# RWKV-style token mixing with windowed pooling and a feed-forward block

A Trainium2 kernel in Tile, and a series of changes to it. Each change is traced through the code, then its result is given.

The kernel handles 256 tokens of width 2048. Most weights are loaded on the sync queue into `raw`, split by ScalarE and VectorE into high and low F32R parts, and multiplied into PSUM as three products. The input products are Python generators in `queue`; `fill` and `finish` interleave their steps with the recurrent part, which runs over four chunks of 64 tokens. PSUM is divided into three `mm` banks and five `rw` banks, and most tags of `rp` and `act` have one slot, so a tile gets its slot only after the last reader of the tile before it. Tile derives waits from these accesses; after `rctx.close()` the rest of the output products and the feed-forward part reuse the space.

## The inputs

The reference program's inputs, by name, type and shape:

~~~text
x: float32 [1, 256, 2048]
p: float32 [1, 1, 256, 256]
attn_norm: float32 [1, 2048]
w_in: float32 [1, 2048, 4384]
mu_shift: float32 [1, 3360]
w_vres_dn: float32 [0, 2048, 32]
mu_vres: float32 [0, 32]
v0: float32 [0, 1024]
v_up: float32 [0, 32, 1024]
pool_w: float32 [1, 4, 256, 256]
pool_scale: float32 [1, 1024]
w0: float32 [1, 1024]
w_up: float32 [1, 64, 1024]
a0: float32 [1, 1024]
a_up: float32 [1, 64, 1024]
g_up: float32 [1, 160, 1024]
k_k: float32 [1, 1024]
k_a: float32 [1, 1024]
r_k: float32 [1, 16, 64]
gn_g: float32 [1, 1024]
gn_b: float32 [1, 1024]
w_out: float32 [1, 2048, 2048]
mlp_norm: float32 [1, 2048]
w_ffn_up: float32 [1, 2048, 8192]
w_ffn_down: float32 [1, 8192, 2048]
ple_norm: float32 [1, 2048]
w_ple_gate: float32 [1, 2048, 2048]
w_ple_proj: float32 [1, 256, 2048]
final_norm: float32 [2048]
~~~

## The kernel

This version passes the check below. Parts that the changes do not touch are left out, as marked.

~~~python
import math
from contextlib import ExitStack
import concourse.bass as bass
import concourse.tile as tile
from concourse import mybir
from concourse._compat import with_exitstack
from concourse.masks import make_block_diagonal, make_identity, make_upper_triangular
F32 = mybir.dt.float32
F32R = mybir.dt.float32r
AF = mybir.ActivationFunctionType
ALU = mybir.AluOpType
AX = mybir.AxisListType
PSUM = bass.MemoryType.PSUM
T = 256
D = 2048
NK = D // 128
FF = 8192
NORM_EPS = 1e-6
GN_EPS = 64e-5
WDEC = math.exp(-0.5)
WINDOWS = (2, 4, 8, 16)
NSPLIT = 2
PARAM_COLS = {}
# ... lines 24 to 32 left out
NPAR = _o
# ... lines 34 to 53 left out
):
    nc = tc.nc
    const = ctx.enter_context(tc.tile_pool(name="const", bufs=1))
    wp = ctx.enter_context(tc.tile_pool(name="wp", bufs=3))
    act = ctx.enter_context(tc.tile_pool(name="act", bufs=1))
    psm = ctx.enter_context(tc.tile_pool(name="psm", bufs=3, space=PSUM))
    rctx = ctx.enter_context(ExitStack())
    psr = rctx.enter_context(tc.tile_pool(name="psr", bufs=5, space=PSUM))
    mc = rctx.enter_context(tc.tile_pool(name="mc", bufs=1))
    more = []
    def mm_bank(name):
        if more:
            turns["mm"] += 1
            if turns["mm"] % 4 == 0:
                return more[0].tile([128, 512], F32, tag="mmx", name=name)
        return psm.tile([128, 512], F32, tag="mm", name=name)
    def rw_bank(name):
        return psr.tile([128, 512], F32, tag="rw", name=name)
    par_sb = const.tile([128, NPAR], F32, name="par_sb")
# ... lines 73 to 76 left out
    eps_n = const.tile([128, 1], F32, name="eps_n")
    warm = const.tile([128, 1], F32, name="warm")
# ... lines 79 to 81 left out
    eps_g = const.tile([128, 1], F32, name="eps_g")
    nc.vector.memset(eps_g, GN_EPS)
    ident = const.tile([128, 128], F32, name="ident")
    make_identity(nc, ident)
    ones = const.tile([128, 128], F32, name="ones")
    nc.vector.memset(ones, 1.0)
    cmask = mc.tile([128, 128], F32, name="cmask")
    rmask = mc.tile([128, T], F32, name="rmask")
    states = [mc.tile([128, 2, 4, 64], F32, name=f"state{i}") for i in range(2)]
    make_block_diagonal(nc, cmask, 64)
    cen = mc.tile([128, 128], F32, name="cen")
    nc.vector.scalar_tensor_tensor(cen, cmask, -1.0 / 64.0, ident, op0=ALU.mult, op1=ALU.add)
    jsel = mc.tile([128, 46], F32, name="jsel")
# ... lines 95 to 99 left out
    cmask1 = mc.tile([128, 128], F32, name="cmask1")
# ... lines 101 to 104 left out
    edge = mc.tile([128, 4, 16], F32, name="edge")
# ... lines 106 to 109 left out
    def make_bands():
        wband = mc.tile([128, 4, 272], F32, tag="wband", name="wband")
# ... lines 112 to 121 left out
    omu = mc.tile([128, m1 - m0], F32, name="omu")
    nc.vector.tensor_scalar(omu, par_sb[:, m0:m1], -1.0, 1.0, op0=ALU.mult, op1=ALU.add)
    oka = mc.tile([128, 8], F32, name="oka")
# ... lines 125 to 128 left out
    def ring(tag, dt, name):
        if extra:
            turns[tag] += 1
            if turns[tag] % 4 == 0:
                return extra[0].tile([128, 1024], dt, tag=f"{tag}x", name=name)
        return wp.tile([128, 1024], dt, tag=tag, name=name)
    def load_raw(src, n, name):
        raw = ring("raw", F32, f"raw_{name}")
        nc.sync.dma_start(raw[:, 0:n], src)
        return raw
    def split_w(raw, name):
        wh, wl = ring("wh", F32R, f"wh_{name}"), ring("wl", F32R, f"wl_{name}")
        with tc.high_priority(20000):
            for a in range(2):
                nc.scalar.activation(wh[:, a * 512 : (a + 1) * 512], raw[:, a * 512 : (a + 1) * 512], AF.Copy)
            nc.vector.tensor_tensor(wl, raw, wh.bitcast(F32), op=ALU.subtract)
        return [(t_h, t_l) for t_h, t_l in zip((wh[:, 0:512], wh[:, 512:1024]), (wl[:, 0:512], wl[:, 512:1024]))]
    def split_sb(h_ap, l_ap, src_ap):
        nc.scalar.activation(h_ap, src_ap, AF.Copy)
        nc.vector.tensor_tensor(l_ap, src_ap, h_ap.bitcast(F32), op=ALU.subtract)
    def prod_cols(banks, tiles, wh, wl, ah, al, first, last, ct0=0):
        for ct, c0 in enumerate(tiles, ct0):
            o = banks[ct // 2][:, (ct % 2) * T : (ct % 2 + 1) * T]
            w_h, w_l = wh[:, c0 : c0 + 128], wl[:, c0 : c0 + 128]
            nc.tensor.matmul(o, w_h, ah, start=first and ct % 2 == 0, stop=False, skip_group_check=True)
            nc.tensor.matmul(o, w_h, al, start=False, stop=False, skip_group_check=True)
            nc.tensor.matmul(o, w_l, ah, start=False, stop=last, skip_group_check=True)
    def prod_toks(banks, wh, wl, ah, al, first, last, tts=(0, 1), n=512):
        for tt in tts:
            a_h, a_l = ah[:, tt * 128 : (tt + 1) * 128], al[:, tt * 128 : (tt + 1) * 128]
            o = banks[tt][:, 0:n]
            nc.tensor.matmul(o, a_h, wh[:, 0:n], start=first, stop=False)
            nc.tensor.matmul(o, a_h, wl[:, 0:n], start=False, stop=False)
            nc.tensor.matmul(o, a_l, wh[:, 0:n], start=False, stop=last)
    def gemm_cols(src, acts, name, consume, hooks=()):
        banks = [mm_bank(f"{name}_b{i}") for i in range(2)]
        nkp = src.shape[0]
        hooks = dict(hooks)
        parts = []
        for kp in range(nkp):
            if kp in hooks:
                hooks[kp]()
            raw = load_raw(src[kp].rearrange("p a n -> p (a n)"), 1024, f"{name}_{kp}")
            for a, (wh, wl) in enumerate(split_w(raw, f"{name}_{kp}")):
                parts.append((kp * 2 + a, wh, wl))
            if kp == 0:
                continue
            groups = [parts] if kp == 1 else [[p_] for p_ in parts]
            for group in groups:
                for half in range(2):
                    for k, wh, wl in group:
                        ah, al = acts(k)
                        for ct in (2 * half, 2 * half + 1):
                            prod_cols(banks[half : half + 1], (ct * 128,), wh, wl, ah, al, k == 0, k == 2 * nkp - 1, ct % 2)
                            yield 0.36
            parts = []
        consume(banks)
    def gemm_toks(src, acts, name, consume, kps=None, hooks=(), banks=None, begin=True, end=True):
        banks = [mm_bank(f"{name}_b{i}") for i in range(2)] if banks is None else banks
        kps = list(range(src.shape[0])) if kps is None else kps
        hooks = dict(hooks)
        for i, kp in enumerate(kps):
            if kp in hooks:
                hooks[kp]()
            raw = load_raw(src[kp].rearrange("p a n -> p (a n)"), 1024, f"{name}_{kp}")
            ws = split_w(raw, f"{name}_{kp}")
            order_ = [(a, tt) for a in range(2) for tt in range(2)]
            if i == 0:
                order_.sort(key=lambda at: at[1])
            for a, tt in order_:
                k = kp * 2 + a
                a_ = acts(k)
                ah, al = a_ if isinstance(a_, tuple) else (a_[:, 0, :], a_[:, 1, :])
                prod_toks(banks, *ws[a], ah, al, begin and i + a == 0, end and i == len(kps) - 1 and a == 1, (tt,))
                yield 0.68
        if end:
            consume(banks)
# ... lines 206 to 214 left out
    def advance():
# ... lines 216 to 219 left out
        except StopIteration:
            queue.pop(0)
            return 0.0
    def fill(us):
        while us > 0 and queue:
            us -= advance()
    def finish(gen):
        while any(g is gen for g in queue):
            advance()
    def queued(gen):
        queue.append(gen)
        return gen
    def run(gen):
        for _ in gen:
            pass
    def a8(slot, name, dt=F32):
        return act.tile([128, 2048], dt, tag=f"a{slot}", name=name)
    def rms_stat(srcs, name):
        s4 = const.tile([128, 2, 2], F32, tag="s4", bufs=2, name=f"s4_{name}")
        for tt in range(2):
            for hf in range(2):
                junk = fp.tile([128, 1024], F32, tag="t", bufs=2, name=f"junk_{name}{tt}{hf}")
# ... lines 242 to 244 left out
        ss = const.tile([128, 2], F32, tag="ss", bufs=2, name=f"ss_{name}")
        nc.vector.tensor_tensor(ss, s4[:, :, 0], s4[:, :, 1], op=ALU.add)
        return ss
    def rms_inv(ss, name):
        rs = const.tile([128, 2], F32, tag="rs", bufs=2, name=f"rs_{name}")
# ... lines 250 to 257 left out
    rp = rctx.enter_context(tc.tile_pool(name="rp", bufs=1))
    def e4(tag):
        return rp.tile([128, 4, T], F32, tag=tag, name=f"{tag}_t")
    hsel = mc.tile([128, 128], F32, name="hsel")
# ... lines 262 to 264 left out
    qmask = mc.tile([128, 8, 32], F32, name="qmask")
# ... lines 266 to 271 left out
    def flat(t_):
        return t_.rearrange("p a t -> p (a t)")
# ... lines 274 to 282 left out
    xq = [rp.tile([128, 2, 4, T], F32, tag="AR", bufs=2, name=f"xq{i}") for i in range(2)]
# ... lines 284 to 289 left out
    def squares(q):
        xr_ = xq[q // 2][:, q % 2]
        sq = rp.tile([128, 4, T], F32, tag=f"q{q}", name=f"sqx{q}")
# ... lines 293 to 296 left out
    def load_wag(tag, k0, n, eng=nc.sync):
        wr = rp.tile([128, n, 288], F32, tag=tag, name=f"wag{k0}")
        eng.dma_start(wr, w_wag[:, k0 : k0 + n, :])
        return [wr[:, i, :] for i in range(n)]
    def wag_prod(k):
        for tt in range(2):
# ... lines 303 to 305 left out
            )
    def load_wags(eng, *parts):
        for tg, k0, n in parts:
            wr.update(zip(range(k0, k0 + n), load_wag(tg, k0, n, eng)))
# ... lines 310 to 335 left out
    rs1 = const.tile([128, 2], F32, tag="rs", bufs=2, name="rs_n1")
    with tc.high_priority(30000):
        nc.scalar.activation(rs1, sbank[:, 0:2], AF.Sqrt, bias=eps_n, scale=1.0 / D)
        nc.vector.reciprocal(rs1, rs1)
        s_bc = mc.tile([128, 4, 272], F32, tag="wband", name="s_bc")[:, 0, 0:T]
        s_ps = rw_bank("s_ps")[:, 0:T]
        dgs = rp.tile([128, 2, 128], F32, tag="gu", name="dgs")
# ... lines 343 to 347 left out
    for k in range(14, NK):
        wag_prod(k)
    def normed(*groups):
        with tc.high_priority(20000):
            xs, hs = [], []
# ... lines 353 to 364 left out
    zf = mc.tile([128, 3, T], F32, name="zf")
    zwa, zg, zg2 = zf[:, 0], zf[:, 1], zf[0:64, 2]
    def wag_out():
        wagS = rp.tile([128, 576], F32, tag="SC", bufs=2, name="wagS")
# ... lines 369 to 384 left out
        nc.scalar.activation(zf[32:64, 2, :], zf[0:32, 2, :], AF.Copy)
    def z_product(i, tag, mu_name, gi, hooks=()):
        box = []
        def consume(banks):
            dst = e4(tag)
            for p in range(4):
                c = PARAM_COLS[mu_name] - m0 + 4 * gi + p
                with tc.high_priority(30000):
                    shift_evac(dst[:, p, :], banks[p // 2][:, p % 2 * T : (p % 2 + 1) * T], col(mu_name, 4 * gi + p), omu[:, c : c + 1])
            box.append(dst)
        return box, queued(gemm_cols(w_in[i + gi], hT, f"{tag}{gi}", consume, hooks))
    def pair_tile(tag, name, **kw):
        t_ = rp.tile([128, 2, 512], F32R, tag=tag, name=name, **kw)
        return t_[:, 0, :], t_[:, 1, :]
    def head_sums(src, name, pieces):
        b = rw_bank(name)
        n = T // pieces
        for q in range(pieces):
            for p in range(4):
                nc.tensor.matmul(
                    b[p * 32 : (p + 1) * 32, 0:n], jsel[:, 14 - 2 * q : 46 - 2 * q], src[:, p, q * n : (q + 1) * n],
                    start=q == 0, stop=q == pieces - 1, skip_group_check=True,
                )
        return b[:, 0:n]
# ... lines 409 to 419 left out
    def yb(gi, i):
        if gi == 0:
            return ybuf[:, i * 1024 : (i + 1) * 1024].rearrange("p (a t) -> p a t", a=4)
        return e4(("tF", "tB")[i])
    LO, HI = slice(0, 64), slice(64, 128)
    u_rows, v_rows = (LO, HI), (HI, LO)
    a_slot, r_slot = (0, 1), (1, 0)
    pcs = rp.tile([128, 2, 4, 4], F32, tag="pc", name="pcs")
    def rwkv_lora(gi):
        raw = rp.tile([128, 512], F32, tag="tF", name=f"wa{gi}")
        nc.sync.dma_start(raw, wa_up[:, gi * 512 : (gi + 1) * 512])
        st = {}
        sg, aa = e4("tA"), e4("tD")
        for half in range(2):
            if half:
                fill(0.7)
            bw, ba = rw_bank("lw"), rw_bank("la")
            for bk, r in ((bw, slice(0, 64)), (ba, slice(64, 128))):
                for j in range(2):
                    pc_ = slice((half * 2 + j) * 128, (half * 2 + j + 1) * 128)
                    nc.tensor.matmul(bk[:, j * T : (j + 1) * T], raw[r, pc_], zwa[r], start=j == 0, stop=True, skip_group_check=True)
            for j in range(2):
                p = half * 2 + j
                nc.scalar.activation(sg[:, p, :], bw[:, j * T : (j + 1) * T], AF.Sigmoid, bias=col("w0", 4 * gi + p))
                nc.scalar.activation(aa[:, p, :], ba[:, j * T : (j + 1) * T], AF.Sigmoid, bias=col("a0", 4 * gi + p))
        cs = e4("tB")
        for p in range(4):
            nc.vector.tensor_tensor_scan(cs[:, p, :], rmask, sg[:, p, :], 0.0, op0=ALU.mult, op1=ALU.add)
        P, EI = e4("tA"), e4("tC")
        nc.scalar.activation(P, cs, AF.Exp, scale=-WDEC)
        nc.scalar.activation(EI, cs, AF.Exp, scale=WDEC)
        pc = pcs[:, gi]
        nc.vector.tensor_copy(pc, P.rearrange("p a (c t) -> p a c t", t=64)[:, :, :, 63])
        st.update(P=P, EI=EI, aa=aa, pc=pc)
        return st
    def rwkv_k(gi, st, zk):
# ... lines 456 to 463 left out
        rn = rp.tile([128, 32], F32, tag="rn", name=f"rn{gi}")
        rnq = rp.tile([128, T], F32, tag="sq", name=f"rnq{gi}")
# ... lines 466 to 484 left out
        AR = rp.tile([128, 4, 4, 2, 64], F32, tag="AR", bufs=2, name=f"AR{gi}")
        BK = rp.tile([128, 4, 4, 2, 64], F32, tag="BK", name=f"BK{gi}")
        def v3(t_):
            return t_.rearrange("p a (c t) -> p (a c) t", t=64)
        def slot(t_, i):
            return t_.rearrange("p a c i t -> p (a c) i t")[:, :, i, :]
# ... lines 491 to 513 left out
    def rwkv_scores(gi, st, cs=(0, 1, 2, 3)):
        AR, BK = st["AR"], st["BK"]
        if 0 in cs:
            st["SC"] = rp.tile([128, 2, 4, 8, 64], F32, tag="SC", bufs=2, name=f"SC{gi}")
        SC = st["SC"]
        cm = (cmask, cmask1)[gi].rearrange("s (k t) -> s k t", k=2)
        for c in cs:
            if c:
                fill(2.6)
            bks = [rw_bank(f"sc{e}") for e in range(2)]
            for p in range(4):
                for e in range(2):
                    nc.tensor.matmul(
                        bks[e][:, p * 128 : (p + 1) * 128],
                        BK[e * 64 : (e + 1) * 64, p, c].rearrange("p i t -> p (i t)"),
                        AR[e * 64 : (e + 1) * 64, p, c].rearrange("p i t -> p (i t)"),
                        start=True, stop=True,
                    )
            for e in range(2):
                nc.vector.tensor_tensor(
                    SC[:, :, c].rearrange("s k (p e) t -> s k p e t", e=2)[:, :, :, e, :],
                    bks[e].rearrange("s (p k t) -> s k p t", k=2, t=64),
                    cm.unsqueeze(2).to_broadcast([128, 2, 4, 64]), op=ALU.mult,
                )
    def rwkv_sources(gi, st):
        BK, pc = st["BK"], st["pc"]
        for c in range(3):
            for p in range(4):
                bkc = BK[:, p, c].rearrange("p i t -> p (i t)")
                nc.scalar.activation(bkc, bkc, AF.Copy, scale=pc[:, p, c : c + 1])
        fill(5.0)
        if gi:
            q2, q3 = (rp.tile([128, n, 4, 128], F32, tag=tg, name=f"BKt1{tg}") for tg, n in (("q2", 2), ("q3", 1)))
            BKt = [q2[:, 0], q2[:, 1], q3[:, 0]]
        else:
            b3 = rp.tile([128, 3, 4, 128], F32, tag="BKt", name="BKt0")
            BKt = [b3[:, c] for c in range(3)]
        for c in range(3):
            b = rw_bank("bkt")
            for p in range(4):
                nc.tensor.transpose(b[:, p * 128 : (p + 1) * 128], BK[:, p, c].rearrange("p i t -> p (i t)"), ident)
            nc.scalar.activation(BKt[c].rearrange("s p j -> s (p j)"), b, AF.Copy)
        st["BKt"] = BKt
    def solved(gi, st):
        return st["SC"][:, a_slot[gi]].rearrange("s c h t -> s (c h) t")
    def inverse(sts):
        AT, X, tmp = (
            rp.tile([128, 32, 32], F32, tag=tg, name=nm) for nm, tg in (("AT", "tB"), ("X", "tD"), ("tmp", "tE"))
        )
        parts = [(solved(gi, st), slice(gi * 64 + q * 32, gi * 64 + q * 32 + 32), slice(q * 32, q * 32 + 32))
                 for gi, st in enumerate(sts) for q in range(2)]
        for a_, r, t_ in parts:
            nc.scalar.activation(tmp[r], a_[r, :, t_], AF.Copy)
        nc.gpsimd.memset(X, 0.0)
        nc.gpsimd.memset(X.rearrange("u j t -> u (j t)")[:, ::33], 1.0)
        yield
        for hf in range(2):
            h = slice(hf * 16, hf * 16 + 16)
            nc.vector.transpose(AT.rearrange("u s t -> u t s")[:, h], tmp.rearrange("s u t -> s t u")[:, h])
            yield
        for k in range(31):
            n, m = k + 1, 31 - k
            t_ = tmp.rearrange("u j t -> u (j t)")[:, 0 : n * m].rearrange("u (j t) -> u j t", t=m)
            nc.vector.tensor_tensor(
                t_, X[:, 0:n, k : k + 1].to_broadcast([128, n, m]),
                AT[:, k, n:32].unsqueeze(1).to_broadcast([128, n, m]), op=ALU.mult,
            )
            nc.vector.tensor_tensor(X[:, 0:n, n:32], X[:, 0:n, n:32], t_, op=ALU.add)
            yield
        T1G = rp.tile([128, 32, 32], F32, tag="tB", name="T1G")
        for hf in range(2):
            h = slice(hf * 16, hf * 16 + 16)
            nc.vector.transpose(T1G.rearrange("t u j -> t j u")[:, h], X[:, h])
            yield
        for hf in range(2):
            h = slice(hf * 16, hf * 16 + 16)
            nc.vector.transpose(tmp.rearrange("j u t -> j t u")[:, h], X.rearrange("u j t -> u t j")[:, h])
            yield
        for a_, r, t_ in parts:
            nc.scalar.activation(a_[r, :, t_], tmp[r], AF.Copy)
        sts[0]["T1G"] = T1G
        yield
    def rwkv_merge(sts):
        T1G = sts[0]["T1G"]
        pairs = [(solved(gi, st), slice(gi * 64, gi * 64 + 32), slice(gi * 64 + 32, gi * 64 + 64)) for gi, st in enumerate(sts)]
        for hf in range(2):
            b = rw_bank("gm")
            for u in range(16):
                uu = hf * 16 + u
                for a_, top, low in pairs:
                    nc.tensor.matmul(b[low, u * 32 : u * 32 + 32], a_[top, uu, 32:64], T1G[top, uu, :], start=True, stop=True)
            for a_, top, low in pairs:
                nc.scalar.activation(T1G[low, hf * 16 : hf * 16 + 16].rearrange("t u j -> t (u j)"), b[low, :], AF.Copy)
        fill(2.6)
        for hf in range(2):
            b = rw_bank("qm")
            for u in range(16):
                uu = hf * 16 + u
                for a_, top, low in pairs:
                    nc.tensor.matmul(b[top, u * 32 : u * 32 + 32], T1G[low, uu, :], a_[low, uu, 32:64], start=True, stop=True)
            for a_, top, low in pairs:
                nc.scalar.activation(
                    a_[top, hf * 16 : hf * 16 + 16, 32:64], b[top, :].rearrange("j (u t) -> j u t", t=32), AF.Copy
                )
    def bonus_sums(gi, st):
        nb = head_sums(st["rk"], "bsum", 1)
        st["bs"] = rp.tile([128, T], F32, tag="sq", name=f"bs{gi}")
        with tc.high_priority(30000):
            nc.scalar.activation(st["bs"], nb, AF.Copy)
    def bonus(st, zv):
        bon = st["rk"]
        for p, b in enumerate(head_spread(st["bs"], "bon")):
            with tc.high_priority(30000):
                nc.vector.tensor_tensor(bon[:, p, :], b, zv[:, p, :], op=ALU.mult)
    def rwkv_values(gi, st, zv):
        bonus(st, zv)
        if gi:
            uv = a8(0, "UV1").rearrange("s (c h i) -> s c h i", c=4, h=8)
            UV = [uv[:, c] for c in range(4)]
        else:
            uvs = [rp.tile([128, 2, 8, 64], F32, tag=f"q{i}", name=f"UV0_{i}") for i in range(2)]
            UV = [uvs[c // 2][:, c % 2] for c in range(4)]
        for tt in range(2):
            b = rw_bank("vt")
            for p in range(4):
                nc.tensor.matmul(b[:, p * 128 : (p + 1) * 128], zv[:, p, tt * 128 : (tt + 1) * 128], cen, start=True, stop=True)
            for i in range(2):
                nc.scalar.activation(flat3(UV[2 * tt + i])[v_rows[gi]], b[i * 64 : (i + 1) * 64, :], AF.Copy)
        st["UV"] = UV
    def rwkv_core(sts):
        Rs = rp.tile([128, 2, 8, 64], F32, tag="tD", name="R")
        yss = [rp.tile([128, 2, 8, 64], F32, tag=tg, name=f"ys{gi}") for gi, tg in enumerate(("tE", "zv"))]
        SCs, UVs, ARs, BKts = ([st[k] for st in sts] for k in ("SC", "UV", "AR", "BKt"))
        def half(b, rows, part):
            return b[rows, part * 256 : part * 256 + 256]
        def direct(bs, c, p):
            for e in range(2):
                for gi in range(2):
# ... lines 652 to 656 left out
                    )
        def through_state(c, cur, bs, part):
            for p in range(4):
                for gi, e in ((0, 0), (1, 1), (1, 0), (0, 1)):
                    r = slice(e * 64, e * 64 + 64)
                    nc.tensor.matmul(
                        half(bs[e], (u_rows, v_rows)[part][gi], part)[:, p * 64 : p * 64 + 64],
                        ARs[gi][r, p, c, (a_slot, r_slot)[part][gi], :], cur[r, gi, p, :],
                        start=False, stop=False, skip_group_check=True,
                    )
        def by_parity(t_):
            return t_.rearrange("s (p e) i -> s e p i", e=2)
        def quarter(b):
            return b.rearrange("s (p i) -> s p i", i=64)
        bs = [rw_bank(f"dy{e}") for e in range(2)]
        for p in range(4):
            direct(bs, 0, p)
        norms = []
        for c in range(4):
            cur, nxt = states[c % 2], states[(c + 1) % 2]
            if c > 0:
                through_state(c, cur, bs, 0)
            R = Rs[:, c % 2]
            with tc.high_priority(30000):
                for e in range(2):
                    nc.scalar.activation(by_parity(R)[:, e], quarter(half(bs[e], slice(0, 128), 0)), AF.Copy)
                if 0 < c < 3:
                    nc.vector.tensor_tensor(nxt, cur, pcs[:, :, :, c : c + 1].to_broadcast([128, 2, 4, 64]), op=ALU.mult)
            if c > 0:
                through_state(c, cur, bs, 1)
            fill(1.5)
            us = rw_bank("us")
            bn = [rw_bank(f"dy{e}") for e in range(2)] if c < 3 else None
            for h in range(8):
                for gi in range(2):
                    nc.tensor.matmul(
                        us[u_rows[gi], h * 64 : h * 64 + 64], SCs[gi][u_rows[gi], a_slot[gi], c, h, :], R[u_rows[gi], h, :],
                        start=True, stop=True,
                    )
                if c < 3 and h % 2:
                    direct(bn, c + 1, h // 2)
            with tc.high_priority(30000):
                nc.scalar.activation(flat3(UVs[0][c])[LO], us[LO, :], AF.Copy)
                nc.vector.tensor_copy(flat3(UVs[1][c])[HI], us[HI, :])
            fill(1.5)
            if c < 3:
                for gi in range(2):
                    for h in range(8):
                        e, p = h % 2, h // 2
                        o = gi * 256 + p * 64
                        nc.tensor.matmul(
# ... lines 708 to 711 left out
                with tc.high_priority(30000):
                    if c == 0:
                        nc.scalar.activation(nxt, add, AF.Copy)
                    else:
                        nc.vector.tensor_tensor(nxt, nxt, add, op=ALU.add)
            for h in range(8):
                p, e = h // 2, h % 2
                for gi in range(2):
                    nc.tensor.matmul(
                        half(bs[e], v_rows[gi], 1)[:, p * 64 : p * 64 + 64], SCs[gi][:, r_slot[gi], c, h, :], UVs[gi][c][:, h, :],
                        start=False, stop=True, skip_group_check=True,
                    )
            for gi in range(2):
                rows = slice(c % 2 * 64, c % 2 * 64 + 64)
                for e in range(2):
                    nc.scalar.activation(by_parity(yss[gi][rows, c // 2])[:, e], quarter(half(bs[e], v_rows[gi], 1)), AF.Copy)
            bs = bn
            if c < 3:
                fill(1.8)
            if c % 2:
                norms.append([group_norm(gi, c // 2, yss[gi][:, c // 2]) for gi in range(2)])
        return norms
    def flat3(t_):
        return t_.rearrange("s h i -> s (h i)")
    def group_norm(gi, tt, ysb):
        with tc.high_priority(25000):
            vs = rp.tile([128, 8], F32, tag="gv", bufs=2, name=f"gv{gi}{tt}")
            sq = rp.tile([128, 8, 64], F32, tag="sq", name=f"sqy{gi}{tt}")
            nc.scalar.activation(sq, ysb, AF.Square)
            nc.vector.tensor_reduce(vs, sq, axis=AX.X, op=ALU.add)
            nc.scalar.activation(vs, vs, AF.Sqrt, bias=eps_g, scale=1.0 / 64.0)
            nc.vector.reciprocal(vs, vs)
            nc.vector.tensor_tensor(ysb, ysb, vs.unsqueeze(2).to_broadcast([128, 8, 64]), op=ALU.mult)
        return ysb
    def group_out(gi, tt, ysb, YT):
        b = rw_bank("yt")
        for p in range(4):
            nc.tensor.transpose(b[:, p * 128 : (p + 1) * 128], flat3(ysb)[:, p * 128 : (p + 1) * 128], ident)
        for p in range(4):
            nc.scalar.activation(
                YT[:, p, tt * 128 : (tt + 1) * 128], b[:, p * 128 : (p + 1) * 128], AF.Identity,
                scale=col("gn_g", 4 * gi + p), bias=col("gn_b", 4 * gi + p),
            )
    def gate_load(gi):
        raw = rp.tile([128, 768], F32, tag="gu", name=f"gu{gi}")
        nc.sync.dma_start(raw[:, 0:512], g_up[0:128, gi * 512 : (gi + 1) * 512])
        for half in range(2):
            c0 = gi * 512 + half * 256
            nc.sync.dma_start(raw[half * 32 : half * 32 + 32, 512:768], g_up[128:160, c0 : c0 + 256])
        return raw
    def rwkv_gates(raw):
        banks = [rw_bank("gt") for half in range(2)]
        for p in range(4):
            o = banks[p // 2][:, p % 2 * T : (p % 2 + 1) * T]
            nc.tensor.matmul(o, raw[:, p * 128 : (p + 1) * 128], zg, start=p % 2 == 0, stop=False, skip_group_check=True)
        for j in range(2):
            for half in range(2):
                r = slice(half * 32, half * 32 + 32)
                nc.tensor.matmul(
                    banks[half][:, j * T : (j + 1) * T], raw[r, 512 + j * 128 : 640 + j * 128], zg2[r],
                    start=False, stop=True, skip_group_check=True,
                )
        return banks
    def rwkv_out(YT, bon, banks, mg):
        yf = flat(YT)
        for half in range(2):
            hs = slice(half * 512, (half + 1) * 512)
            nc.vector.tensor_tensor(yf[:, hs], yf[:, hs], flat(bon)[:, hs], op=ALU.add)
            nc.vector.tensor_tensor(yf[:, hs], yf[:, hs], banks[half], op=ALU.mult)
            split_sb(mg[:, hs], mg[:, 1024 + half * 512 : 1536 + half * 512], yf[:, hs])
    def pool_in(i, banks):
        zt = rp.tile([128, 2, 512], F32, tag="zr" if i else "zk", name=f"zt{i}")
        with tc.high_priority(30000):
            for tt in range(2):
                nc.scalar.activation(zt[:, tt], banks[tt], AF.Copy)
        return zt
    def pool_chunk(i, zt):
        ds_ = []
        for wi in range(2):
            g = 2 * i + wi
            bank = rw_bank(f"pd{g}")
            for ct in range(2):
                c = slice(wi * 256 + ct * 128, wi * 256 + ct * 128 + 128)
                nc.tensor.matmul(
                    bank[:, ct * T : ct * T + 144], zt[:, 0, c], wband[:, g, 0:144],
                    start=ct == 0, stop=False, skip_group_check=True,
                )
                nc.tensor.matmul(
                    bank[:, ct * T + 128 : ct * T + T], zt[:, 1, c], wband[:, g, 144:272],
                    start=False, stop=True, skip_group_check=True,
                )
            dh, dl = pair_tile((("tA", "tC"), ("q0", "q1"))[i][wi], f"d{g}")
            split_sb(dh, dl, bank)
            ds_.append([t_.rearrange("p (a t) -> p a t", a=2) for t_ in (dh, dl)])
        return ds_
    def pool_weights(i):
        praw = load_raw(pool_w[i].rearrange("p w k n -> p (w k n)"), 1024, f"pw{i}")
        t_ = rp.tile([128, 2, 2, 512], F32R, tag=("BK", "AR")[i], bufs=1 + i, name=f"pws{i}")
        for wi in range(2):
            split_sb(t_[:, wi, 0], t_[:, wi, 1], praw[:, wi * 512 : (wi + 1) * 512])
        return [(t_[:, wi, 0], t_[:, wi, 1]) for wi in range(2)]
    def pool_mix(i, ds_, pws):
        mp = a8((2, 5)[i], f"mp{i}", F32R)
        with tc.high_priority(30000):
            for wi in range(2):
                wh, wl = pws[wi]
                g = 2 * i + wi
                dh, dl = ds_[wi]
                bank = rw_bank(f"pm{g}")
                for k in range(2):
                    prod_cols([bank], (k * 256, k * 256 + 128), wh, wl, dh[:, k, :], dl[:, k, :], k == 0, k == 1)
                for ct in range(2):
                    j = 2 * wi + ct
                    src = bank[:, ct * T : (ct + 1) * T]
                    h_ap = mp[:, j * T : (j + 1) * T]
                    nc.scalar.activation(h_ap, src, AF.Copy, scale=col("pool_scale", 2 * g + ct))
                    nc.vector.scalar_tensor_tensor(
                        mp[:, 1024 + j * T : 1024 + (j + 1) * T], src, col("pool_scale", 2 * g + ct), h_ap.bitcast(F32),
                        op0=ALU.mult, op1=ALU.subtract,
                    )
        return mp
    zk0, p_zk0 = z_product(4, "zk", "mu_k", 0)
    zr0, p_zr0 = z_product(2, "zr", "mu_r", 0)
    zv0, p_zv0 = z_product(6, "zv", "mu_v", 0)
    zk1, p_zk1 = z_product(4, "zk", "mu_k", 1)
    zr1, p_zr1 = z_product(2, "zr", "mu_r", 1)
    zv1, p_zv1 = z_product(6, "zv", "mu_v", 1)
    pool, mixes, xr = [], [], []
    p_zp0 = queued(gemm_toks(w_in[0], hT, "zp0", lambda banks: pool.append(pool_in(0, banks))))
    p_zp1 = queued(gemm_toks(w_in[1], hT, "zp1", lambda banks: pool.append(pool_in(1, banks))))
    def mix(k):
        m, j = mixes[k // 4], k % 4
        return m[:, j * T : (j + 1) * T], m[:, 1024 + j * T : 1024 + (j + 1) * T]
    def residual(banks, n):
        for tt in range(2):
            xs = xr[tt][:, n * 512 : (n + 1) * 512]
            with tc.high_priority(30000):
                nc.vector.tensor_tensor(xs, banks[tt], xs, op=ALU.add)
    fill(3.0)
    wag_out()
    fill(14.0)
    st0 = rwkv_lora(0)
    finish(p_zk0)
    wband = make_bands()
    rwkv_k(0, st0, zk0[0])
    finish(p_zr0)
    rwkv_r(0, st0, zr0[0])
    fill(7.0)
    rwkv_scores(0, st0)
    rwkv_sources(0, st0)
    bonus_sums(0, st0)
    finish(p_zv0)
    fill(4.0)
    st1 = rwkv_lora(1)
    rwkv_values(0, st0, zv0[0])
    finish(p_zk1)
    rwkv_k(1, st1, zk1[0])
    finish(p_zr1)
    rwkv_r(1, st1, zr1[0])
    fill(7.0)
    rwkv_scores(1, st1)
    sts = (st0, st1)
    beside += [inverse(sts), 1.0, 0.0]
    rwkv_sources(1, st1)
    bonus_sums(1, st1)
    finish(p_zv1)
    gu = gate_load(0)
    fill(4.0)
    rwkv_values(1, st1, zv1[0])
    while beside:
        fill(1.0)
    rwkv_merge(sts)
    fill(3.0)
    norms = rwkv_core(sts)
    finish(p_zp1)
    xr.extend(a8(3 + tt, f"x{tt}") for tt in range(2))
    for tt in range(2):
        nc.sync.dma_start(xr[tt], x[tt * 128 : (tt + 1) * 128, :])
    YTs = [yb(gi, 1) for gi in range(2)]
    pws = [pool_weights(i) for i in range(2)]
    ds0 = pool_chunk(0, pool[0])
    for gi in range(2):
        group_out(gi, 0, norms[0][gi], YTs[gi])
    ds1 = pool_chunk(1, pool[1])
    mixes.append(pool_mix(0, ds0, pws[0]))
    o0 = [mm_bank(f"o0_b{i}") for i in range(2)]
    p_o0 = [queued(gemm_toks(w_out[0], mix, "o0", None, kps, (), o0, kps[0] == 0, False)) for kps in ((0, 1), (2, 3))]
    fill(1.4)
    for gi in range(2):
        group_out(gi, 1, norms[1][gi], YTs[gi])
    mixes.append(pool_mix(1, ds1, pws[1]))
    mgs = []
    for gi in range(2):
        banks = rwkv_gates(gu)
        if gi == 0:
            gu = gate_load(1)
        mgs.append(a8(gi, f"mg{gi}", F32R))
        rwkv_out(YTs[gi], sts[gi]["rk"], banks, mgs[gi])
        fill(3.0)
    finish(p_o0[0])
    finish(p_o0[1])
    mixes += mgs
    order.close()
    rctx.close()
    fp = ctx.enter_context(tc.tile_pool(name="fp", bufs=1))
    extra.append(fp)
    more.append(ctx.enter_context(tc.tile_pool(name="psx", bufs=1, space=PSUM)))
    psw = ctx.enter_context(tc.tile_pool(name="psw", bufs=2, space=PSUM))
    def wide_bank(name):
        return psw.tile([128, 2, 512], F32, tag="wide", name=name)
    def gemm_wide(src, acts, name, consume):
        for half in range(2):
            bank = wide_bank(f"{name}_w{half}")
            for kq in range(4):
                raw = load_raw(src[half, kq].rearrange("p a n -> p (a n)"), 1024, f"{name}{half}_{kq}")
                for a, (wh, wl) in enumerate(split_w(raw, f"{name}{half}_{kq}")):
                    for b in range(2):
                        k = kq * 4 + 2 * a + b
                        hl = acts(k)
                        for ct in range(2):
                            c = slice(b * 256 + ct * 128, b * 256 + ct * 128 + 128)
                            nc.tensor.matmul(
                                bank[:, ct, :].rearrange("p (s t) -> p s t", s=2), wh[:, c], hl,
                                start=k == 0, stop=False, skip_group_check=True,
                            )
                            nc.tensor.matmul(
                                bank[:, ct, 0:T], wl[:, c], hl[:, 0, :], start=False, stop=k == 15, skip_group_check=True
                            )
            consume(half, bank)
    def transposed(name):
        hl = fp.tile([128, 2, NK, T], F32R, tag="h2", name=name)
        h, l = hl[:, 0], hl[:, 1]
        def part(norm, n):
            for j2 in range(2 * n, 2 * n + 2):
                if j2 % 2 == 0:
                    b = wide_bank(f"{name}t")
                for jj in range(2):
                    j = 2 * j2 + jj
                    for tt in range(2):
                        nc.tensor.transpose(
                            b[:, j2 % 2, jj * T + tt * 128 : jj * T + (tt + 1) * 128], xr[tt][:, j * 128 : (j + 1) * 128], ident
                        )
                for jj in range(2):
                    j = 2 * j2 + jj
                    src = b[:, j2 % 2, jj * T : (jj + 1) * T]
                    nc.scalar.activation(h[:, j, :], src, AF.Copy, scale=col(norm, j))
                    nc.vector.scalar_tensor_tensor(
                        l[:, j, :], src, col(norm, j), h[:, j, :].bitcast(F32), op0=ALU.mult, op1=ALU.subtract
                    )
        return part, lambda k: hl[:, :, k, :]
    h2_part, h2 = transposed("h2")
    for n in range(4):
        done = lambda banks: residual(banks, n)
        if n == 0:
            run(gemm_toks(w_out[n], mix, f"o{n}", done, (4, 5, 6, 7), (), o0, False))
        else:
            run(gemm_toks(w_out[n], mix, f"o{n}", done))
        h2_part("mlp_norm", n)
    s2 = const.tile([128, 2], F32, name="s2sq")
    def inv_ms():
        ss2 = rms_stat(xr, "n2")
        nc.vector.tensor_scalar(s2, ss2, 1.0 / D, NORM_EPS, op0=ALU.mult, op1=ALU.add)
        nc.vector.reciprocal(s2, s2)
    kept = []
    keep_at = ["yd"] * 5 + ["a5", "ys", "th"]
    def keep():
        kp = len(kept)
        where = keep_at[kp]
        raw = load_raw(w_gate[3, kp].rearrange("p a n -> p (a n)"), 1024, f"gk{kp}")
        if where == "a5":
            w = a8(5, f"gk{kp}", F32R)
            wh, wl = w[:, 0:1024], w[:, 1024:2048]
        else:
            bufs = {"yd": 10, "ys": 2, "th": 2}[where]
            wh, wl = (fp.tile([128, 1024], F32R, tag=where, bufs=bufs, name=f"gk{kp}{c}") for c in "hl")
        for a in range(2):
            nc.scalar.activation(wh[:, a * 512 : (a + 1) * 512], raw[:, a * 512 : (a + 1) * 512], AF.Copy)
        nc.vector.tensor_tensor(wl, raw, wh.bitcast(F32), op=ALU.subtract)
        kept.append([(wh[:, c : c + 512], wl[:, c : c + 512]) for c in (0, 512)])
    SEVEN = (2, 4, 7, 9, 11, 13)
    F_A11, F_A12, F_A22, F_S1, F_S3, F_S2, F_S4 = range(7)
    def mm(o, l, r, first, last):
        nc.tensor.matmul(o, l, r, start=first, stop=last, skip_group_check=True)
# ... lines 995 to 999 left out
    def square_plain(src, pr):
        d = fp.tile([128, 1024], F32R, tag="yd", bufs=10, name=f"yd{pr}")
# ... lines 1002 to 1006 left out
    def square_seven(src, pr, q):
        if q < 4:
            y = a8((0, 1, 2, 5)[q], f"ys{pr}", F32R)[:, 0:1792]
        else:
            y = fp.tile([128, 1792], F32R, tag="ys", bufs=2, name=f"ys{pr}")
        yh, yl = (y[:, c : c + 896].rearrange("p (f t) -> p f t", t=128) for c in (0, 896))
        k1t0, k1t1, k2t0, k2t1 = (src[:, c * 128 : (c + 1) * 128] for c in range(4))
        sf = fp.tile([128, 4, 128], F32, tag="u", bufs=3, name=f"sf{pr}")
# ... lines 1015 to 1023 left out
    def weights_seven(ra, rb, name):
        b11, b21, b12, b22 = ra[:, 0:512], ra[:, 512:1024], rb[:, 0:512], rb[:, 512:1024]
        t = [fp.tile([128, 1024], F32, tag="t", bufs=2, name=f"t{i}_{name}") for i in range(2)]
        th = [fp.tile([128, 1024], F32R, tag="th", bufs=2, name=f"th{i}_{name}") for i in range(2)]
        tl = [fp.tile([128, 1024], F32R, tag="tl", bufs=2, name=f"tl{i}_{name}") for i in range(2)]
# ... lines 1029 to 1043 left out
        def half(h_, l_, c):
            return h_[:, c * 512 : (c + 1) * 512], l_[:, c * 512 : (c + 1) * 512]
# ... lines 1046 to 1050 left out
    def sweep(src, acts, np_, name, residual_, hooks=()):
# ... lines 1052 to 1062 left out
        for i in range(npair):
# ... lines 1064 to 1066 left out
            if i in SEVEN:
# ... lines 1068 to 1076 left out
                if fin:
                    u = [fp.tile([128, 512], F32, tag="u", bufs=3, name=f"u{c}_{name}") for c in range(3)]
# ... lines 1079 to 1099 left out
    def ffn_half(hf):
        acts = []
        for i in range(8):
            f = hf * 8 + i
            def square(bi, bank):
                r = fp.tile([128, 512], F32, tag="r", bufs=2, name=f"r{f}_{bi}")
# ... lines 1106 to 1123 left out
    ph, pl = (fp.tile([128, 512], F32R, tag="u", bufs=3, name=nm) for nm in ("ph", "pl"))
# ... lines 1125 to 1135 left out
    ss4 = const.tile([128, 2, 5], F32, name="ss4")
    nc.vector.memset(ss4, NORM_EPS)
    pre = const.tile([128, 2], F32, name="pre")
    msq = const.tile([128, 2], F32, name="msq")
    def gated(tt, n0, n, slot, src, last=False):
        ns = slice(n0, n0 + n)
        g_ = fp.tile([128, 512], F32, tag="r", bufs=2, name=f"gate{n0}{tt}")
# ... lines 1143 to 1158 left out
    def gated_both(n):
        return lambda banks: [gated(tt, n * 512, 512, n, banks[tt]) for tt in range(2)]
# ... lines 1161 to 1173 left out
    def final(tt, cut):
        sc = const.tile([128, 1], F32, name=f"rsf{tt}")
# ... lines 1176 to 1195 left out
    def cols(v):
        return np.reshape(v, (-1, 128)).T
# ... lines 1198 to 1238 left out
def kernel(**inputs):
# ... lines 1240 to 1246 left out
    for name, v in _layout(inputs).items():
        v = _np.ascontiguousarray(v)
        arrays[f"in_{name}_dram"] = v
        args.append(nc.dram_tensor(f"in_{name}_dram", v.shape, _mybir.dt.from_np(v.dtype), kind="ExternalInput").ap())
    args.append(nc.dram_tensor("out_0_dram", (T, D), _mybir.dt.float32, kind="ExternalOutput").ap())
# ... lines 1252 to 1256 left out
~~~

## The check

Each version is built for the chip and then run in the instruction-level simulator with its race detector on. The run must end, and the outputs must be finite and agree with the reference within bounds. A version can fail by a data race (a PSUM bank conflict among them), a semaphore race, a deadlock, NaN or inf, wrong values, a read of memory that it has not written, or a refusal by the build. The simulator fills memory that was never written with NaN and refuses most reads of bytes that still belong to an earlier tile. Tile gives a tile its slot at its first write; tiles of one tag take their slots in the order in which the code first writes them, while other ready work may be reordered; a deadlock over slots is found when the kernel is built.

## Change 1, to the kernel above

~~~diff
--- before.py
+++ after.py
@@ -789,7 +789,7 @@
         ds_ = []
         for wi in range(2):
             g = 2 * i + wi
-            bank = rw_bank(f"pd{g}")
+            bank = mm_bank(f"pd{g}")
             for ct in range(2):
                 c = slice(wi * 256 + ct * 128, wi * 256 + ct * 128 + 128)
                 nc.tensor.matmul(
@@ -800,7 +800,7 @@
                     bank[:, ct * T + 128 : ct * T + T], zt[:, 1, c], wband[:, g, 144:272],
                     start=False, stop=True, skip_group_check=True,
                 )
-            dh, dl = pair_tile((("tA", "tC"), ("q0", "q1"))[i][wi], f"d{g}")
+            dh, dl = pair_tile(("tA", "tC")[wi], f"d{g}")
             split_sb(dh, dl, bank)
             ds_.append([t_.rearrange("p (a t) -> p a t", a=2) for t_ in (dh, dl)])
         return ds_
~~~

The change moves the `pool_chunk` banks from the `rw` ring to the `mm` ring and puts the pairs of both chunks in `tA` and `tC` instead of giving the second chunk `q0` and `q1`. Two things are to be checked: whether `pool_mix(0, ...)` can finish reading `d0` and `d1` before `d2` and `d3` need their slots, and whether the three `mm` slots serve every `pd` and `o0` bank in turn.

`tA` and `tC` have one slot each. `d2` and `d3` are written in `pool_chunk(1, ...)`, which stands before `pool_mix(0, ds0, pws[0])`, the reader of `d0` and `d1`. So the `split_sb` into `d2` waits for the 12 matmuls of `pm0` (two `k`, two column tiles, three products). Those need `d0`, `pws[0]` and an `rw` bank. The banks just ahead of `pm0` in that ring are the two `yt` banks of `group_out(gi, 0, ...)`; no `pd` bank is in the ring any more. Nothing in this chain reads `d2` or `d3`, so the matmuls run and both slots come free.

The `mm` ring receives `pd0`, `pd1`, `pd2`, `pd3`, `o0_b0`, `o0_b1`, after the `zp1` banks that `pool_in` copies out. `pd3` follows the split of `pd0`, which needs only the slot of `d0`. `o0_b0` follows the split of `pd1`. `o0_b1` needs one more slot, and the split of `pd2` or `pd3` frees it once `pm0` and `pm1` have read. `pool_mix` takes no `mm` bank, so the chain ends in work that can run.

Verdict: it passes the check.

Result: the version passed the check.

## Change 2, to the kernel above

~~~diff
--- before.py
+++ after.py
@@ -617,7 +617,7 @@
                 )
     def bonus_sums(gi, st):
         nb = head_sums(st["rk"], "bsum", 1)
-        st["bs"] = rp.tile([128, T], F32, tag="sq", name=f"bs{gi}")
+        st["bs"] = rp.tile([128, T], F32, tag="gu", name=f"bs{gi}")
         with tc.high_priority(30000):
             nc.scalar.activation(st["bs"], nb, AF.Copy)
     def bonus(st, zv):
@@ -684,7 +684,7 @@
                     nc.vector.tensor_tensor(nxt, cur, pcs[:, :, :, c : c + 1].to_broadcast([128, 2, 4, 64]), op=ALU.mult)
             if c > 0:
                 through_state(c, cur, bs, 1)
-            fill(1.5)
+            fill(2.4)
             us = rw_bank("us")
             bn = [rw_bank(f"dy{e}") for e in range(2)] if c < 3 else None
             for h in range(8):
@@ -698,7 +698,7 @@
             with tc.high_priority(30000):
                 nc.scalar.activation(flat3(UVs[0][c])[LO], us[LO, :], AF.Copy)
                 nc.vector.tensor_copy(flat3(UVs[1][c])[HI], us[HI, :])
-            fill(1.5)
+            fill(2.4)
             if c < 3:
                 for gi in range(2):
                     for h in range(8):
@@ -727,7 +727,7 @@
                     nc.scalar.activation(by_parity(yss[gi][rows, c // 2])[:, e], quarter(half(bs[e], v_rows[gi], 1)), AF.Copy)
             bs = bn
             if c < 3:
-                fill(1.8)
+                fill(2.4)
             if c % 2:
                 norms.append([group_norm(gi, c // 2, yss[gi][:, c // 2]) for gi in range(2)])
         return norms
@@ -832,9 +832,9 @@
         return mp
     zk0, p_zk0 = z_product(4, "zk", "mu_k", 0)
     zr0, p_zr0 = z_product(2, "zr", "mu_r", 0)
-    zv0, p_zv0 = z_product(6, "zv", "mu_v", 0)
     zk1, p_zk1 = z_product(4, "zk", "mu_k", 1)
     zr1, p_zr1 = z_product(2, "zr", "mu_r", 1)
+    zv0, p_zv0 = z_product(6, "zv", "mu_v", 0)
     zv1, p_zv1 = z_product(6, "zv", "mu_v", 1)
     pool, mixes, xr = [], [], []
     p_zp0 = queued(gemm_toks(w_in[0], hT, "zp0", lambda banks: pool.append(pool_in(0, banks))))
@@ -860,10 +860,7 @@
     rwkv_scores(0, st0)
     rwkv_sources(0, st0)
     bonus_sums(0, st0)
-    finish(p_zv0)
-    fill(4.0)
     st1 = rwkv_lora(1)
-    rwkv_values(0, st0, zv0[0])
     finish(p_zk1)
     rwkv_k(1, st1, zk1[0])
     finish(p_zr1)
@@ -873,33 +870,27 @@
     sts = (st0, st1)
     beside += [inverse(sts), 1.0, 0.0]
     rwkv_sources(1, st1)
+    finish(p_zv0)
+    fill(4.0)
+    rwkv_values(0, st0, zv0[0])
     bonus_sums(1, st1)
     finish(p_zv1)
-    gu = gate_load(0)
     fill(4.0)
     rwkv_values(1, st1, zv1[0])
+    gu = gate_load(0)
     while beside:
         fill(1.0)
     rwkv_merge(sts)
     fill(3.0)
     norms = rwkv_core(sts)
-    finish(p_zp1)
-    xr.extend(a8(3 + tt, f"x{tt}") for tt in range(2))
-    for tt in range(2):
-        nc.sync.dma_start(xr[tt], x[tt * 128 : (tt + 1) * 128, :])
     YTs = [yb(gi, 1) for gi in range(2)]
-    pws = [pool_weights(i) for i in range(2)]
+    pws = [pool_weights(0)]
     ds0 = pool_chunk(0, pool[0])
     for gi in range(2):
         group_out(gi, 0, norms[0][gi], YTs[gi])
-    ds1 = pool_chunk(1, pool[1])
-    mixes.append(pool_mix(0, ds0, pws[0]))
-    o0 = [mm_bank(f"o0_b{i}") for i in range(2)]
-    p_o0 = [queued(gemm_toks(w_out[0], mix, "o0", None, kps, (), o0, kps[0] == 0, False)) for kps in ((0, 1), (2, 3))]
-    fill(1.4)
+    fill(4.0)
     for gi in range(2):
         group_out(gi, 1, norms[1][gi], YTs[gi])
-    mixes.append(pool_mix(1, ds1, pws[1]))
     mgs = []
     for gi in range(2):
         banks = rwkv_gates(gu)
@@ -908,9 +899,21 @@
         mgs.append(a8(gi, f"mg{gi}", F32R))
         rwkv_out(YTs[gi], sts[gi]["rk"], banks, mgs[gi])
         fill(3.0)
-    finish(p_o0[0])
-    finish(p_o0[1])
-    mixes += mgs
+    finish(p_zp1)
+    xr.extend(a8(3 + tt, f"x{tt}") for tt in range(2))
+    for tt in range(2):
+        nc.sync.dma_start(xr[tt], x[tt * 128 : (tt + 1) * 128, :])
+    mixes += [pool_mix(0, ds0, pws[0]), None] + mgs
+    o0 = [mm_bank(f"o0_b{i}") for i in range(2)]
+    def out0(*kps):
+        return gemm_toks(w_out[0], mix, "o0", lambda banks: residual(banks, 0), kps, (), o0, 4 in kps, 2 in kps)
+    run(out0(4, 5))
+    pws.append(pool_weights(1))
+    ds1 = pool_chunk(1, pool[1])
+    run(out0(6, 7))
+    mixes[1] = pool_mix(1, ds1, pws[1])
+    run(out0(0, 1))
+    run(out0(2, 3))
     order.close()
     rctx.close()
     fp = ctx.enter_context(tc.tile_pool(name="fp", bufs=1))
@@ -961,11 +964,8 @@
         return part, lambda k: hl[:, :, k, :]
     h2_part, h2 = transposed("h2")
     for n in range(4):
-        done = lambda banks: residual(banks, n)
-        if n == 0:
-            run(gemm_toks(w_out[n], mix, f"o{n}", done, (4, 5, 6, 7), (), o0, False))
-        else:
-            run(gemm_toks(w_out[n], mix, f"o{n}", done))
+        if n:
+            run(gemm_toks(w_out[n], mix, f"o{n}", lambda banks: residual(banks, n)))
         h2_part("mlp_norm", n)
     s2 = const.tile([128, 2], F32, name="s2sq")
     def inv_ms():
~~~

The change delays the `zv0` product and `rwkv_values(0, ...)`, moves `bs` to tag `gu`, lengthens the core's fills, and reorders the tail so that `o0` accumulates `mgs` first. Two things are to be checked: whether `mg0` and `mg1` can take their `act` slots while `p_zp1` may have reads left, and whether `bs0`, `bs1` and the gate loads follow one another in `gu` without a circular wait.

`mg0` takes `a0`, whose previous tile in code order is `a8(0, "UV1")`, read in `rwkv_core`. Tiles of a tag follow in order, so `a0` holds nothing that `p_zp1` still reads. For `a1` the direction of the wait decides: the steps of `p_zp1` need `hT`, `wp` tiles, `mm` banks and, for the copy in `pool_in`, the `zr` slot, and none of these waits for `mg1`. The `o0` banks are asked for after `finish(p_zp1)`, as are `x0`, `x1` and both `mp` tiles. So no step of `p_zp1` waits for any of them. `pool_chunk(0, pool[0])` no longer stands behind `finish(p_zp1)`, but the eleven `fill(2.4)` of `rwkv_core` can take up to four steps of 0.68 each, 44 in all. That is more than the 32 steps and one last resumption of `p_zp0`, so `pool[0]` exists.

In `gu`, one slot, the tiles after `dgs` are `bs0`, `bs1`, `gu0`, `gu1`. `rwkv_values(0, ...)` reads `bs0` before `bonus_sums(1, st1)` writes `bs1`. `rwkv_values(1, ...)` reads `bs1` before `gate_load(0)`. `rwkv_gates(gu)` reads `gu0` before `gate_load(1)`. Every reader precedes the next first write, so no circle arises.

The sum in `o0` starts once, in `out0(4, 5)` through `4 in kps`. `out0(2, 3)` alone ends it, after `mixes[1]` has been set.

Verdict: it passes the check.

Result: the version passed the check.

## Change 3, on top of change 2

~~~diff
--- before.py
+++ after.py
@@ -617,7 +617,7 @@
                 )
     def bonus_sums(gi, st):
         nb = head_sums(st["rk"], "bsum", 1)
-        st["bs"] = rp.tile([128, T], F32, tag="gu", name=f"bs{gi}")
+        st["bs"] = rp.tile([128, T], F32, tag="sq", name=f"bs{gi}")
         with tc.high_priority(30000):
             nc.scalar.activation(st["bs"], nb, AF.Copy)
     def bonus(st, zv):
@@ -875,9 +875,9 @@
     rwkv_values(0, st0, zv0[0])
     bonus_sums(1, st1)
     finish(p_zv1)
+    gu = gate_load(0)
     fill(4.0)
     rwkv_values(1, st1, zv1[0])
-    gu = gate_load(0)
     while beside:
         fill(1.0)
     rwkv_merge(sts)
~~~

The change returns `bs` from tag `gu` to tag `sq` and issues `gate_load(0)` before the fill and `rwkv_values(1, ...)`. Two things are to be checked: whether `gate_load(0)` can take the `gu` slot at its new place, and whether `bs0` can leave the single `sq` slot for `rnq1` without its reader in `bonus` waiting on work that follows `rwkv_k(1, ...)`.

Without `bs`, the one slot of `gu` serves `dgs`, `gu0` and `gu1`. `dgs` belongs to the norm step, ahead of every `z_product`, and `rwkv_gates(gu)` reads `gu0` before `gate_load(1)` is called. The earlier gate load finds its slot, so this place holds.

`sq` also has one slot, and its first writes in code order begin with `rnq0`, `bs0`, `rnq1`, `bs1`. `bs0` is read by `head_spread(st["bs"], "bon")` in `bonus`, inside `rwkv_values(0, ...)`. The version it starts from calls that after `rwkv_scores(1, st1)` and `rwkv_sources(1, st1)`. The body of `head_spread` is left out; like `head_sums`, it is taken to use `rw` banks. In that ring they follow eight `sc` banks (four chunks, two each) and three `bkt` banks, and a tag is first written in code order.

The `sc` matmuls read `BK` and `AR` of `st1`, which `rwkv_k(1, ...)` makes after forming `rnq1`. So `rnq1` waits for `bs0` to leave `sq`; `bs0` waits for the spread; the spread waits for `rw` banks behind `sc`; `sc` waits for `BK`, hence for `rnq1`. The circle is closed with one slot.

Verdict: it deadlocks.

Result: the version deadlocked.

~~~text
DeadlockException: Deadlock detected!
Tile gu1_3421 (needed by I-3422, InstDMACopy from kernel.py::757) is waiting for a slot of tag 'gu' of pool 'rp' (bufs=1); all of that tag's slots are held by gu0_2433.
Tile x1_3454 (needed by I-3456, InstDMACopy from kernel.py::905) is waiting for a slot of tag 'a4' of pool 'act' (bufs=1); all of that tag's slots are held by hTl0_157.
Tile x0_3453 (needed by I-3455, InstDMACopy from kernel.py::905) is waiting for a slot of tag 'a3' of pool 'act' (bufs=1); all of that tag's slots are held by hTh1_156.
Tile X_1981 (needed by I-1987, InstMemset from kernel.py::567) is waiting for a slot of tag 'tD' of pool 'rp' (bufs=1); all of that tag's slots are held by tD_t_1339.
[cut]
~~~

## Change 4, to the kernel above

~~~diff
--- before.py
+++ after.py
@@ -873,6 +873,9 @@
     sts = (st0, st1)
     beside += [inverse(sts), 1.0, 0.0]
     rwkv_sources(1, st1)
+    finish(p_zv0)
+    fill(4.0)
+    rwkv_values(0, st0, zv0[0])
     bonus_sums(1, st1)
     finish(p_zv1)
     gu = gate_load(0)
~~~

The change adds `finish(p_zv0)`, a fill and another `rwkv_values(0, ...)` after `rwkv_sources(1, st1)`, keeping the earlier call. Two things are to be checked: whether the added call's read of `bs0` can complete given that `rnq1` takes the same `sq` slot in `rwkv_k(1, ...)`, and whether its read of `zv0` can complete given when `p_zv1` fills the `zv` slot.

`sq` has one slot, and its first writes begin with `rnq0`, `bs0`, `rnq1`, `bs1`. `bs0` now has two readers: `bonus` in the call after `rwkv_lora(1)`, and `bonus` in the added call. A tile leaves its slot only after its last reader, so the earlier call frees nothing, and `rnq1` waits for the added one.

The added call spreads `bs0` into `rw` banks. In that ring the eight `sc` banks of `rwkv_scores(1, st1)` and the three `bkt` banks come first, and first writes keep code order. `sc` multiplies `BK` and `AR` of `st1`, which `rwkv_k(1, ...)` makes past `rnq1`. Hence `rnq1` waits for `bs0`, `bs0` for the added spread, the spread for the `sc` banks, and those for `rnq1`: a closed circle over one slot.

The `zv` slot also stays with `zv0` until the added call has read it, so `zv1` hangs on the same call. That is met second: `p_zv1` is queued behind `p_zr1`, and `finish(p_zr1)` stands after `rwkv_k(1, ...)`, where `rnq1` already stands still.

Verdict: it deadlocks.

Result: the version deadlocked.

~~~text
DeadlockException: Deadlock detected!
Tile x1_3380 (needed by I-3382, InstDMACopy from kernel.py::892) is waiting for a slot of tag 'a4' of pool 'act' (bufs=1); all of that tag's slots are held by hTl0_157.
Tile gu1_3564 (needed by I-3565, InstDMACopy from kernel.py::757) is waiting for a slot of tag 'gu' of pool 'rp' (bufs=1); all of that tag's slots are held by gu0_2437.
Tile x0_3379 (needed by I-3381, InstDMACopy from kernel.py::892) is waiting for a slot of tag 'a3' of pool 'act' (bufs=1); all of that tag's slots are held by hTh1_156.
Tile X_2268 (needed by I-2274, InstMemset from kernel.py::567) is waiting for a slot of tag 'tD' of pool 'rp' (bufs=1); all of that tag's slots are held by tD_t_1418.
[cut]
~~~

## Change 5, on top of change 2

~~~diff
--- before.py
+++ after.py
@@ -883,8 +883,12 @@
     rwkv_merge(sts)
     fill(3.0)
     norms = rwkv_core(sts)
+    finish(p_zp1)
+    xr.extend(a8(3 + tt, f"x{tt}") for tt in range(2))
+    for tt in range(2):
+        nc.sync.dma_start(xr[tt], x[tt * 128 : (tt + 1) * 128, :])
     YTs = [yb(gi, 1) for gi in range(2)]
-    pws = [pool_weights(0)]
+    pws = [pool_weights(i) for i in range(2)]
     ds0 = pool_chunk(0, pool[0])
     for gi in range(2):
         group_out(gi, 0, norms[0][gi], YTs[gi])
~~~

The change adds, right after `rwkv_core`, `finish(p_zp1)`, the `xr` allocation with its loads, and `pool_weights` for both chunks, while the later copies of these steps stay. Two things are to be checked: whether the second `x0` and `x1` can be placed in `a3` and `a4` while `xr[0]` and `xr[1]` stay in use, and whether both `pws1` tiles fit the two `AR` slots.

The later `xr.extend` appends two more tiles as `xr[2]` and `xr[3]`. The loop after it loads `xr[tt]` for `tt` 0 and 1, which are the first `x0` and `x1`. The appended tiles are never written, and a tile takes its slot at its first write, so `a3` and `a4` each serve one `x` tile. That tile is first written after `finish(p_zp1)`, when every product reading `hT` has been issued in full. The second load puts the same rows of `x` into the same tiles before `residual` first adds to them, so the values stand.

`pool_weights` now runs for 0, 1 and 1 again. The first tile is in `BK`; the other two are in `AR` with `bufs=1 + i`, two slots. Each holds 2 x 2 x 512 values per partition, as many as `AR0` or `AR1`, whose use in `rwkv_core` comes earlier in the code. Both slots therefore come free, one for each `pws1`. `pool_mix(1, ds1, pws[1])` reads the first; `pws[2]` is written but no `pool_mix` reads it.

Verdict: it passes the check.

Result: the version passed the check.

## Change 6, to the kernel above

~~~diff
--- before.py
+++ after.py
@@ -873,11 +873,14 @@
     sts = (st0, st1)
     beside += [inverse(sts), 1.0, 0.0]
     rwkv_sources(1, st1)
+    finish(p_zv0)
+    fill(4.0)
+    rwkv_values(0, st0, zv0[0])
     bonus_sums(1, st1)
     finish(p_zv1)
-    gu = gate_load(0)
     fill(4.0)
     rwkv_values(1, st1, zv1[0])
+    gu = gate_load(0)
     while beside:
         fill(1.0)
     rwkv_merge(sts)
~~~

The change adds a further `rwkv_values(0, ...)` after `rwkv_sources(1, st1)`, preceded by `finish(p_zv0)` and a fill, and issues `gate_load(0)` after `rwkv_values(1, ...)`. Two things are to be checked: whether the later gate load still precedes all reads of `gu` in `rwkv_gates`, and whether `bs0` can serve the added call while `rnq1` needs the single `sq` slot in `rwkv_k(1, ...)`.

`gu` has one slot for `dgs`, `gu0` and `gu1`. `gate_load(0)` fills columns 0 to 511 of all rows, and columns 512 to 767 in rows 0 to 63. `rwkv_gates(gu)` reads just these, far behind `rwkv_core`, and `gate_load(1)` follows the first such read. Moving the load behind `rwkv_values(1, ...)` keeps it ahead of all its readers.

`bs0` and `rnq1` share the single `sq` slot, written in that order. `bonus` reads `bs0` in the call after `rwkv_lora(1)` and once more in the added call, so the slot is released only by the added call, and `rnq1` in `rwkv_k(1, ...)` waits for it.

The added spread of `bs0` takes `rw` banks. Ahead of them in code order are eight `sc` banks and three `bkt` banks of `st1`. The `sc` matmuls need the `BK` and `AR` that `rwkv_k(1, ...)` makes after `rnq1`. So `rnq1` waits for the spread, the spread's banks wait for the `sc` banks, and the `sc` banks wait for `rnq1`. No step of the three can go first.

Verdict: it deadlocks.

Result: the version deadlocked.

~~~text
DeadlockException: Deadlock detected!
Tile x1_3380 (needed by I-3382, InstDMACopy from kernel.py::892) is waiting for a slot of tag 'a4' of pool 'act' (bufs=1); all of that tag's slots are held by hTl0_157.
Tile gu1_3564 (needed by I-3565, InstDMACopy from kernel.py::757) is waiting for a slot of tag 'gu' of pool 'rp' (bufs=1); all of that tag's slots are held by gu0_2504.
Tile x0_3379 (needed by I-3381, InstDMACopy from kernel.py::892) is waiting for a slot of tag 'a3' of pool 'act' (bufs=1); all of that tag's slots are held by hTh1_156.
Tile X_2268 (needed by I-2274, InstMemset from kernel.py::567) is waiting for a slot of tag 'tD' of pool 'rp' (bufs=1); all of that tag's slots are held by tD_t_1418.
[cut]
~~~

## Change 7, on top of change 2

~~~diff
--- before.py
+++ after.py
@@ -727,7 +727,7 @@
                     nc.scalar.activation(by_parity(yss[gi][rows, c // 2])[:, e], quarter(half(bs[e], v_rows[gi], 1)), AF.Copy)
             bs = bn
             if c < 3:
-                fill(2.4)
+                fill(1.8)
             if c % 2:
                 norms.append([group_norm(gi, c // 2, yss[gi][:, c // 2]) for gi in range(2)])
         return norms
~~~

The change shortens the fill at the end of each of the first three chunks of `rwkv_core` from 2.4 to 1.8. Two things are to be checked: whether `p_zp0` has appended `pool[0]` before `pool_chunk(0, pool[0])` indexes it, and whether any steps of `p_zp1` left for later can still read `hT` and take `mm` banks around the writes of `mg0` and `mg1`.

After `finish(p_zv1)` the head of the queue is `p_zp0` or its successor. `p_zp0` has eight loads, since `NK` is 16 and each load carries two k tiles, with four steps of 0.68 per load: 32 steps, then one resumption in which `consume` appends `pool[0]`. In `rwkv_core` two `fill(2.4)` run in each of four chunks, with room for four steps each, giving 32. The three `fill(1.8)` take three steps each, giving 9. These 41 exceed 33 even before the fills ahead of the core are counted, so `pool[0]` exists.

Anything left of `p_zp1` after the core would run in the tail's fills and in `finish(p_zp1)`. `mg0` follows `UV1` in `a0`, so it displaces nothing of `hT`; the steps of `p_zp1` need no `mg` tile, so a wait of `mg1` cannot hold them. `x0`, `x1` and the `mp` tiles come after `finish(p_zp1)`. In `mm` the two `zp1` banks follow the two of `zp0`, which `pool_in` copies out into `zk`, and precede those of `o0`. Two of three slots suffice.

Verdict: it passes the check.

Result: the version passed the check.

## Change 8, to the kernel above

~~~diff
--- before.py
+++ after.py
@@ -164,24 +164,16 @@
         banks = [mm_bank(f"{name}_b{i}") for i in range(2)]
         nkp = src.shape[0]
         hooks = dict(hooks)
-        parts = []
         for kp in range(nkp):
             if kp in hooks:
                 hooks[kp]()
             raw = load_raw(src[kp].rearrange("p a n -> p (a n)"), 1024, f"{name}_{kp}")
             for a, (wh, wl) in enumerate(split_w(raw, f"{name}_{kp}")):
-                parts.append((kp * 2 + a, wh, wl))
-            if kp == 0:
-                continue
-            groups = [parts] if kp == 1 else [[p_] for p_ in parts]
-            for group in groups:
-                for half in range(2):
-                    for k, wh, wl in group:
-                        ah, al = acts(k)
-                        for ct in (2 * half, 2 * half + 1):
-                            prod_cols(banks[half : half + 1], (ct * 128,), wh, wl, ah, al, k == 0, k == 2 * nkp - 1, ct % 2)
-                            yield 0.36
-            parts = []
+                k = kp * 2 + a
+                ah, al = acts(k)
+                for ct in range(4):
+                    prod_cols(banks[ct // 2 : ct // 2 + 1], (ct * 128,), wh, wl, ah, al, k == 0, k == 2 * nkp - 1, ct % 2)
+                    yield 0.36
         consume(banks)
     def gemm_toks(src, acts, name, consume, kps=None, hooks=(), banks=None, begin=True, end=True):
         banks = [mm_bank(f"{name}_b{i}") for i in range(2)] if banks is None else banks
~~~

The change makes `gemm_cols` multiply each weight half as soon as it is split, over all four column tiles, instead of holding the first two loads and grouping their products by bank. Two things are to be checked: whether `start` clears each bank exactly once, before any sum in it begins, and whether the earlier first write of the second bank finds an `mm` slot without a circular wait.

In `prod_cols`, `start` is `first and ct % 2 == 0`, on the `w_h` by `ah` product alone. `first` is `k == 0`, and the passed `ct % 2` is 0 for column tiles 0 and 2. So bank 0 is started once, by tile 0, and bank 1 once, by tile 2. As the Trainium skill's page "PSUM — Partial Sum Buffer" states, such a matmul clears the written-bits of the whole 2 KiB bank in the quadrants it writes. Tiles 1 and 3 come after it in the same bank, find clear bits and overwrite. From `k` 1 to 15 all products add.

Bank 1 is now first written at the third step. Of three `mm` slots, two can still hold the previous product's banks, so it waits for the two `shift_evac` calls that empty one of them. That evacuation is issued by `consume` before the next generator starts. It writes `zk`, `zr` or `zv`, and the earlier tile there is used by `rwkv_k(0, ...)`, `rwkv_r(0, ...)` or `rwkv_values(0, ...)`, each called before the matching second product is finished. The evacuation waits for nothing later, so a slot comes free.

Verdict: it passes the check.

Result: the version passed the check.
